# A change to a kernel

A Trainium2 kernel in raw Bass. Each change is traced through the code before it is run; then its result is given, and at the end why.

## The inputs

From the reference program:

~~~python
D_MODEL = 1024
BATCH = 1
SEQ = 512
DEPTH = 1
RMS_EPS = 1e-6
NEG_INF = -1e30
S5_WIDTH = D_MODEL // 2
S5_GROUP = 16
S5_GROUPS = S5_WIDTH // S5_GROUP
S5_STATE = 64
N_Q_HEADS = 16
N_KV_HEADS = 4
HEAD_DIM = 64
Q_PER_KV = N_Q_HEADS // N_KV_HEADS
WINDOW = 128
ATTN_BLOCK = 128
N_BUCKETS = 32
MAX_DISTANCE = 128
PEER_HEADS = 8
PEER_KEY_DIM = 128
N_SUB_KEYS = 128
N_EXPERTS = N_SUB_KEYS * N_SUB_KEYS
PEER_TOPK = 16
PEER_TOKEN_BLOCK = 128
Q_WIDTH = N_Q_HEADS * HEAD_DIM
KV_WIDTH = N_KV_HEADS * HEAD_DIM
GATE_WIDTH = 2 * D_MODEL
IN_WIDTH = S5_WIDTH + Q_WIDTH + 2 * KV_WIDTH + GATE_WIDTH
DEPTH_2 = 2
A_HEADS = 4
A_QK_DIM = 64
A_V_DIM = 2 * A_QK_DIM
B_Q_HEADS = 8
B_KV_HEADS = 2
B_HEAD_DIM = 64
BAND_BLOCK = 128
C_HEADS = 4
C_Q_RANK = 384
C_KV_RANK = 256
C_NOPE_DIM = 128
C_ROPE_DIM = 64
C_V_DIM = 128
ROPE_THETA = 10000.0
Q_BLOCK = 128
MIX_WIDTH = 512
N_BRANCH = 3
D_FF = 2816
EPS = 1e-6
NEG_INF_2 = -1e30
A_QK_COLS = A_HEADS * 2 * A_QK_DIM
def setup_inputs(seed=0):
    out = dict(first_inputs(seed))
    for name, value in second_inputs(seed + 1).items():
        if name != "x":
            out[name + "_2"] = value
    return out
def setup_inputs(seed=0):
    import zlib
    import numpy as np
    out = dict(_drawn_inputs(seed))
    spreads = {}
    factors = {'ln1_g': 7.16,
     'b_gate': 8.0,
     's5_lambda_re': 8.0,
     's5_log_step': 2.674,
     's5_b_re': 3.605,
     's5_b_im': 3.636,
     's5_c_re': 3.603,
     's5_c_im': 3.57,
     'q_norm_g': 8.0,
     'k_norm_g': 8.0,
     'rel_bias_table': 5.329,
     'attn_sinks': 8.0,
     'ln2_g': 8.0,
     'peer_w_query': 2.982,
     'peer_sub_keys': 2.987,
     'peer_u': 3.305,
     'peer_v': 2.954,
     'b_gate_2': 8.0,
     'b_sinks_2': 25.291,
     'c_q_norm_2': 8.0,
     'c_kv_norm_2': 8.0,
     'a_subln_2': 4.993,
     'ffn2_norm_2': 4.389}
    for name, (base, spread) in spreads.items():
        noise = np.random.default_rng([zlib.crc32(name.encode()), seed]).standard_normal(out[name].shape)
        drawn = base * np.exp(spread * noise) if base else spread * noise
        out[name] = __import__('jax').numpy.asarray(drawn.astype(out[name].dtype))
    for name, factor in factors.items():
        out[name] = (out[name] * factor).astype(out[name].dtype)
    return out
~~~

## The kernel

This version passes the check below. Parts that the changes do not touch are left out, as marked.

~~~python
from contextlib import ExitStack
import numpy as np
import concourse.bass as bass
from concourse import mybir
F32 = mybir.dt.float32
F32R = mybir.dt.float32r
U32 = mybir.dt.uint32
ALU = mybir.AluOpType
ACT = mybir.ActivationFunctionType
AX = mybir.AxisListType
P = 128
T = 512
D = 1024
KD = D // P
# ... lines 15 to 18 left out
S5_TILES = 16
S5_CH = 4
S5_GROUPS = 2 * S5_TILES
LAG = 8
STEPS = T // LAG
HEADS1, KV1 = 16, 4
PEER_H, TOPK, SUBK = 8, 16, 128
PICKS = PEER_H * TOPK
FF = 22
AH, BH = 4, 8
C_SCALE = 192.0 ** -0.5
# ... lines 30 to 47 left out
    "in_c": [[(0, 4), (4, 8)]] * 2 + whole(4, 8), "uq": whole(8, 3), "ukv": whole(4, 2), "uv": [[(0, 8)], [], [], []], "gate_c": whole(8, 8), "br_c": whole(8, 4),
    "out": whole(8, 8), "up2": FFN_UP, "down2": FFN_DOWN,
}
# ... lines 51 to 57 stand in the diff
        self.first = []
        self.loads = []
        for j, parts in enumerate(chunks):
            if j % share:
                self.first.append(self.first[-1])
# ... lines 63 to 76 left out
AT_1, TILES_1, CHUNKS_1 = places(STAGES_1, 0)
# ... lines 78 to 88 left out
        self.sem, self.before, self.per = sem, before, per
    def at(self, n, l, extra=0):
        if l is None:
            return n + extra
        if l is END:
            return self.before + DEPTH * self.per + n + extra
        return l * self.per + (self.before + n) + extra
# ... lines 96 to 99 left out
def build(nc, d):
    ctx = ExitStack()
    with ctx:
        base = (nc.sbuf_base + 511) // 512 * 512
        top = [base]
        def at(name, shape, dt, offset):
            return nc.alloc_sbuf_tensor_at(name, shape, dt, offset=offset)
# ... lines 107 to 127 left out
        late = top[0]
        dist_a = sb("dist_a", [P, 7 * P])
        rel_b = sb("rel_b", [P, 3 * P])
        rope_c = sb("rope_c", [P, T])
        rope_s = sb("rope_s", [P, T])
# ... lines 133 to 146 stand in the diff
            def __init__(self, start):
                self.o = start
            def __call__(self, name, shape, dt=F32):
# ... lines 150 to 180 left out
        s5_z = at("s5_z", [P, 2, S5_TILES, STEPS], F32, place(0))
# ... lines 182 to 190 left out
        grow_a = at("grow_a", [P, S5_TILES, 4 * 16], F32, place(12))
        grow_b = at("grow_b", [P, S5_TILES, 4 * 16], F32, place(14))
        to_state = at("to_state", [P, 2, S5_TILES, P], F32, place(8))
# ... lines 194 to 197 left out
        c_pow = at("c_pow", [P, 2, S5_TILES, LAG, 16], F32, place(16))
# ... lines 199 to 201 left out
        c_re = at("c_re", [P, S5_TILES, 32], F32, place(32))
        assert place(33) <= limit
        c_neg = rstd[:].rearrange("p (t c) -> p t c", c=32)
        d_col = at("d_col", [P, S5_GROUPS], F32, late + 2048)
        powers = at("powers", [P, 2, 3, S5_TILES], F32, late + 2048 + 4 * S5_GROUPS)
        a = Area(mark)
        sgh = a("sgh", [P, S5_CH, T], F32R)
        sgl = a("sgl", [P, S5_CH, T], F32R)
        gate1 = a("gate1", [P, KD, T])
        gate_s = at("gate_s", [P, KD, T], F32, base)
# ... lines 212 to 219 stand in the diff
        at_l = at("at_l", [P, 4, T], F32R, mark + 4 * T * 2)
        work1 = at("work1", [P, 2, T], F32, mark + 4 * T * 6)
        mixl1 = at("mixl1", [P, KD, T], F32R, mark + 4 * T * 8)
# ... lines 223 to 261 left out
        row_use = [row_of[:n + 1].count(r) for n, r in enumerate(row_of)]
        row_last = [max([m for m in range(n) if row_of[m] == r], default=None) for n, r in enumerate(row_of)]
        RAW_FREE = 1 + row_of.index("raw")
        ROWS_W_FREE = 1 + max(n for n, r in enumerate(row_of) if r[0] == "w" and r != "work")
        psum = ctx.enter_context(nc.psum_tensor("bank", [P, 8 * T], F32))
        bank = [psum[:, i * T:(i + 1) * T] for i in range(8)]
# ... lines 268 to 274 stand in the diff
            return Signal(ctx.enter_context(nc.semaphore(name)), before, per)
        def sem(name):
            return ctx.enter_context(nc.semaphore(name))
# ... lines 278 to 320 left out
        bias_in = sem("bias_in")
        stored = sem("stored")
        made = sem("made")
# ... lines 324 to 329 stand in the diff
        s5_powers = sem("s5_powers")
        s5_turned = sem("s5_turned")
        s5_copied = sem("s5_copied")
# ... lines 333 to 338 left out
        s5_c_powers = sem("s5_c_powers")
# ... lines 340 to 342 left out
        s5_y_in = [sem(f"s5_y_in{j}") for j in range(S5_CH)]
# ... lines 344 to 365 left out
        def whole_at(at_, j, l, extra=0):
            if at_.share > 1:
                return product.sem, product.at(done(at_.tile0, l) + j + 1, l, extra)
            return product.sem, product.at(done(at_.tile0 + at_.first[j] + len(at_.chunks[j]), l), l, extra)
# ... lines 370 to 411 left out
        def s5v(name):
            return s5c[:, S5_NAMES.index(name), :]
# ... lines 414 to 418 left out
        def _(sp):
            sp.dma_start(c1[:], d["cols1"]).then_inc(c1_loaded, 16)
            for n in range(2):
                half = slice(n * KD // 2, (n + 1) * KD // 2)
# ... lines 423 to 458 left out
            with sp.Fori(0, DEPTH) as l:
                def base_row(name, r):
                    return l * (total_rows[name] * P) + r * P
                def stage_l(stage, source):
                    a_ = AT_L[stage]
# ... lines 464 to 468 left out
                def ffn(up, down):
                    a_, r = AT_L[up], per["w8_l"]
# ... lines 471 to 476 left out
                    a_, r = AT_L[down], per["w2_l"]
# ... lines 478 to 501 left out
        @block.gpsimd
        def _(gp):
# ... lines 504 to 509 stand in the diff
            def low_half(slot, rslot, w):
                step = 2 * P
                for c0 in range(0, w, step):
                    c = slice(c0, min(c0 + step, w))
                    last = gp.tensor_tensor(wl[:, slot, c], raw[:, rslot, c], f32(wh[:, slot, c]), ALU.subtract)
                return last
            def split(n, l, nblk, extra=0, turns=0, behind_fetch=0):
# ... lines 517 to 519 left out
                if l is not None or n >= RING:
                    gp.wait_ge(product.sem, product.at(done(n + 1 - RING, l), l, extra))
# ... lines 522 to 524 left out
                gp.wait_ge(w_loaded[rslot], landed if l is None else l * (16 * TILES_L // RAWS) + landed + turns)
# ... lines 526 to 528 left out
                if behind_fetch:
                    high.then_inc(high_written.sem, 1)
                    gp.wait_ge(high_written.sem, high_written.at(behind_fetch, l))
                else:
                    gp.drain()
                low_half(slot, rslot, w).then_inc(w_split.sem, 1)
            def stage(at_, l):
                for n, (k0, k1) in enumerate(at_.loads):
                    split(at_.tile0 + n, l, k1 - k0)
            def fetch(n):
                if n == 0 or n == TOPK:
                    gp.wait_ge(p_pick, n // TOPK + 1)
                elif n % WINDOW == 0:
                    gp.wait_ge(p_pick, n // WINDOW + 2)
                if row_of[n] == "raw":
                    gp.wait_ge(w_split.sem, w_split.at(TILES_1, None))
                if row_last[n] is not None:
                    gp.wait_ge(p_mixed, row_last[n] + 1)
                elif row_of[n] == "x0":
                    gp.wait_ge(x_half_read, 1)
                elif row_of[n] in ("w1", "w3"):
                    gp.wait_ge(product.sem, product.at(TILES_1 - 2, None))
                elif row_of[n] == "w0":
                    gp.wait_ge(product.sem, product.at(TILES_1, None))
# ... lines 553 to 567 left out
            with gp.Fori(0, DEPTH) as l:
# ... lines 569 to 573 left out
                def ffn(up, down, hi):
                    a_ = AT_L[up]
# ... lines 576 to 595 left out
        def _(pe):
            def linear(at_, j, l, operand, ready=None, extra=(0, 0), share=(0, 1)):
                b, k_use = chunk_bank(at_, j)
                if share[0] == 0 and (l is not None or k_use > 0):
                    pe.wait_ge(acc_read[b].sem, acc_read[b].at(k_use, l, extra[1]))
                last = at_.chunks[j][-1][1] - 1
                for n, (k0, k1) in enumerate(at_.chunks[j]):
                    tile = at_.tile0 + at_.first[j] + n
                    slot = (tile if l is None else TILES_1 + tile) % RING
                    if share[0] == 0:
                        pe.wait_ge(w_split.sem, w_split.at(tile + 1, l, extra[0]))
                    step = (k1 - k0) // share[1] if share[1] > 1 else k1 - k0
                    for k in range(k0 + share[0] * step, k0 + (share[0] + 1) * step):
                        if ready and j == 0:
                            signal, first = ready
                            pe.wait_ge(signal.sem, signal.at(first + k + 1, l))
                        c = slice((at_.block(j) + k - k0) * P, (at_.block(j) + k - k0 + 1) * P)
                        ah, al = operand(k)
                        pe.matmul(bank[b][:], wh[:, slot, c], ah, start=k == 0, stop=False)
                        pe.matmul(bank[b][:], wh[:, slot, c], al, start=False, stop=False)
                        mm = pe.matmul(bank[b][:], wl[:, slot, c], ah, start=False, stop=k == last)
                    if share[0] == share[1] - 1:
                        mm.then_inc(product.sem, 1)
# ... lines 619 to 635 left out
            def normed(k):
# ... lines 637 to 683 left out
            def value_linear(at_, j0, l, operand):
                part = at_.chunks[j0:j0 + NB]
                first = at_.first[j0]
# ... lines 687 to 719 left out
            for j in range(2, 4):
                linear(AT_1["u"], j, None, normed)
            pe.wait_ge(loaded, LOADS)
            wait_turn(None)
            pe.matmul(turn[0:HEADS1, 0:3 * P], tabs[:, 0:HEADS1], tabs[:, HEADS1:], start=True, stop=True).then_inc(turned.sem, 1)
# ... lines 725 to 738 stand in the diff
                                   (c_re, c_neg)[ri][:, t, :], start=ri == 0, stop=ri == 1)
                if t == S5_TILES - 1:
# ... lines 741 to 746 stand in the diff
                for t in range(8 * half, 8 * half + 8):
                    for ri in range(2):
                        for h in range(2):
                            mm = pe.matmul(in_banks[half][ri][64 * h:64 * h + 64, t % 8 * STEPS:(t % 8 + 1) * STEPS],
                                           to_state[:, ri, t, 64 * h:64 * h + 64], u_step[:, 2 * t + h, :], start=True, stop=True)
                mm.then_inc(s5_in, 1)
            def step_out(t):
                if t == 0:
                    pe.wait_ge(s5_lagged, 16 * (LAG - 1))
                    pe.wait_ge(s5_in_read, 2)
                    pe.wait_ge(s5_state, 1)
                    pe.wait_ge(s5_c_powers, 1)
# ... lines 759 to 762 left out
                for ri in range(2):
                    for h in range(2):
                        r = 64 * h
                        mm = pe.matmul(out_banks[t // 8][h][:, cols], c_pow[r:r + 64, ri, t, :, :].rearrange("p a c -> p (a c)"),
                                       s5_h[r:r + 64, ri, t, :], start=False, stop=ri == 1)
# ... lines 768 to 781 stand in the diff
                        m = OUT_WITH.index(i) * KD + n
                        for t in range(m * S5_TILES // (3 * KD), (m + 1) * S5_TILES // (3 * KD)):
                            step_out(t)
                else:
                    linear(AT_1[stage], jj, None, normed)
                if i in TURN_AFTER:
                    if i == TURN_AFTER[0]:
                        pe.wait_ge(s5_powers, 1)
                        pe.wait_ge(turn_read.sem, turn_read.at(1, None))
# ... lines 791 to 796 stand in the diff
                pe.wait_ge(qk_square, j + 1)
                if j < 8:
                    for qb in range(NB):
                        c = HEADS1 * qb + 2 * j
                        mm = pe.matmul(score[0][:, c:c + 2], qk_work[j % 2][:, qb * P:(qb + 1) * P], halves[:, 0:P:64], start=True, stop=True)
# ... lines 802 to 821 left out
            s0, pairs = 0, HEADS1 * NB // 2
# ... lines 823 to 944 left out
            for q in range(WINDOWS):
                tc, part = divmod(q, 4)
# ... lines 947 to 953 left out
                for n in range(q * WINDOW, (q + 1) * WINDOW):
                    first, last = n % PICKS == 0, n % PICKS == PICKS - 1
# ... lines 956 to 1013 left out
                pe.wait_ge(turn_read.sem, turn_read.at(use["turn"], l))
                pe.wait_ge(total_read.sem, total_read.at(use["total"], l))
# ... lines 1016 to 1073 left out
                pe.wait_ge(total_read.sem, total_read.at(use["total"], l))
# ... lines 1075 to 1082 left out
                        pe.wait_ge(turn_read.sem, turn_read.at(use["turn"], l))
# ... lines 1084 to 1126 left out
        def _(act):
# ... lines 1128 to 1145 left out
                act.wait_ge(summed.sem, summed.at(use.next("total"), l))
# ... lines 1147 to 1164 left out
                act.wait_ge(summed.sem, summed.at(use.next("total"), l))
                inverse_root(rstd[:], total[:], D).then_inc(total_read.sem, 1)
            def token_root(l):
                act.wait_ge(turned.sem, turned.at(use.next("turn"), l))
# ... lines 1169 to 1175 left out
            def batch(norms, banks, l, source, ready, width, hi):
# ... lines 1177 to 1185 left out
                for tiles_ in norms:
                    root = batch_work[tiles_[0]]
                    act.activation(root, root, ACT.Exp, scale=-0.5).then_inc(group_root.sem, 1)
# ... lines 1189 to 1197 left out
            def copy_turn(dst, l, src=None):
                act.wait_ge(turned.sem, turned.at(use.next("turn"), l))
                act.activation(dst, turn[:] if src is None else src, ACT.Copy).then_inc(turn_read.sem, 1)
            def gate(at_, j, l, dst, bias):
                act.wait_ge(*whole_at(at_, j, l))
                b, _k = chunk_bank(at_, j)
                act.activation(dst, bank[b][:], ACT.Tanh, bias=bias, scale=0.5).then_inc(acc_read[b].sem, 1)
            def scan_step():
                act.wait_ge(c1_loaded, 16)
                act.activation(s5v("step"), c1[:, 32:48], ACT.Exp).then_inc(s5_act, 1)
            def scan_decay():
                act.wait_ge(s5_sin, 1)
                act.activation(s5v("mag"), s5v("lrs"), ACT.Exp).then_inc(s5_act, 1)
            def scan_turns():
                act.wait_ge(s5_sin, 2)
                act.activation(s5v("sin"), s5v("r"), ACT.Sin).then_inc(s5_act, 1)
                act.activation(s5v("cos"), s5v("rc"), ACT.Sin).then_inc(s5_act, 1)
# ... lines 1215 to 1223 left out
            for j in range(S5_CH):
# ... lines 1225 to 1229 left out
                act.dma_start(d["u_scratch"][j * P:(j + 1) * P, :], u1[:, j, :]).then_inc(s5_u_out, 16)
            act.wait_ge(loaded, LOADS)
            act.wait_ge(xn_ready.sem, xn_ready.at(KD, None))
            act.activation(c_neg, c_im[:], ACT.Copy, scale=-1.0).then_inc(s5_neg, 1)
            def read_beside(i):
                stage, jj = BESIDE_S5[i]
                if stage == "gate_s":
                    gate(AT_1["gate_s"], jj, None, gate_s[:, jj, :], cs[:, jj:jj + 1])
                    return
                dst = {"q": q1[:, jj, :], "k": q1[:, (8 + jj) % 10, :], "v": work[:, 2 + jj % 2, :]}[stage]
                b, _k = chunk_bank(AT_1[stage], jj)
                act.wait_ge(*whole_at(AT_1[stage], jj, None))
                act.activation(dst, bank[b][:], ACT.Copy).then_inc(acc_read[b].sem, 1)
# ... lines 1243 to 1258 stand in the diff
                part = y_step[:, 16 * half:16 * half + 16, :].rearrange("p (t h) n -> p h t n", h=2)
                for h in range(2):
                    act.activation(part[:, h, :, :], out_banks[half][h][:].rearrange("p (t n) -> p t n", n=STEPS), ACT.Gelu).then_inc(s5_gelu, 1)
            def store_steps(half):
                act.wait_ge(s5_gelu, 2 * half + 2)
                gs = slice(16 * half, 16 * half + 16)
                for a_ in range(LAG):
                    act.dma_start(steps_y[a_][:, gs, :], y_step[16 * a_:16 * a_ + 16, gs, :]).then_inc(s5_y_out, 16)
            def load_features(half):
                act.wait_ge(s5_y_out, 16 * LAG * (half + 1))
                for j in (2 * half, 2 * half + 1):
                    act.dma_start(y_feat[:, j, :], d["y_scratch"][j * P:(j + 1) * P, :]).then_inc(s5_y_in[j], 16)
            for i in range(len(BESIDE_S5)):
# ... lines 1272 to 1285 left out
                if i == 0:
                    load_steps()
                    act.wait_ge(brow_ready, 1)
                    act.dma_start(d["bias_rows"].rearrange("h (q m) -> h q m", q=P),
                                  brow.unsqueeze(1).to_broadcast([HEADS1, P, 3 * P])).then_inc(bias_out, 16)
                if i in TURN_AFTER:
# ... lines 1292 to 1299 stand in the diff
                act.wait_ge(*read_at(AT_1["q" if j < 8 else "k"], j if j < 8 else j - 8, None))
                if j >= 2:
                    act.wait_ge(qk_sum, j - 1)
                act.activation(qk_work[j % 2], q1[:, j, :], ACT.Square).then_inc(qk_square, 1)
            def query_root():
                act.wait_ge(qk_sum, 8)
                act.activation(q_rms[:], score[0][:, 0:HEADS1 * NB], ACT.Sqrt, bias=eps[:], scale=1.0 / 64).then_inc(qk_root, 1)
            def key_root(j):
                act.wait_ge(qk_sum, j + 1)
                act.activation(qk_work[2 + j % 2], score[(j + 1) % 2][:], ACT.Sqrt, bias=eps[:], scale=1.0 / 64).then_inc(qk_root, 1)
            for j in range(2):
                head_squares(j)
            for j in range(4):
# ... lines 1313 to 1316 left out
                act.activation(work[:, j % 2, :], bank[b][:], ACT.Tanh, scale=0.5).then_inc(acc_read[b].sem, 1)
# ... lines 1318 to 1321 left out
                    head_squares(2 * j + 2 + n)
            query_root()
            for j in range(8, 10):
# ... lines 1325 to 1338 stand in the diff
                            p_ = p_tile_1(i)[:, (2 * n + (g == 0 and n == 0)) * P:(2 * n + 2) * P]
                            act.activation(p_, p_, ACT.Exp, bias=stat[:, c + n:c + n + 1], accum_out=stat[:, 8 + c + n:9 + c + n])
                        act.activation(stat[:, 16 + c:18 + c], stat[:, c:c + 2], ACT.Exp,
                                       bias=c1[:, 48 + h:49 + h]).then_inc(exp_ready.sem, 1)
# ... lines 1343 to 1348 left out
            for k in range(KD):
                gain2 = c1[:, C1["ln2"] + k:C1["ln2"] + k + 1]
                high_and_square(k, None, gain2, read_at(AT_1["out"], k, None), False)
                act.activation(xn[:, k, :], x[:, k, :], ACT.Copy, scale=gain2).then_inc(scaled_x, 1)
            act.wait_ge(summed.sem, summed.at(use.next("total"), None))
            act.activation(token_rms[:], total[:, 0:NB], ACT.Sqrt, bias=eps[:], scale=1.0 / D).then_inc(total_read.sem, 1)
# ... lines 1355 to 1375 left out
            for q in range(WINDOWS):
# ... lines 1377 to 1382 left out
                for g, size in enumerate(sizes):
# ... lines 1384 to 1390 left out
                    for n in range(n0, n0 + size):
                        if n >= DIAGS:
                            act.wait_ge(p_mixed, n - DIAGS + 1)
                        act.activation(diag[:, n % DIAGS, :], ident[:], ACT.Copy, scale=weight[:, n:n + 1]).then_inc(p_diag, 1)
# ... lines 1395 to 1407 left out
            with act.Fori(0, DEPTH) as l:
# ... lines 1409 to 1423 left out
                def ffn(up, down, following):
                    root(l)
                    at_ = AT_L[up]
                    first = 0 if up == "up1" else FF
# ... lines 1428 to 1462 left out
                batch(BATCH_A, BANKS_A, l, lambda k: oraw[:, k, :], lambda k: (total_read.sem, total_read.at(use["total"] - 3 + k, l)),
                      [P] * AH, lambda k: oh[:, k, :])
# ... lines 1465 to 1467 left out
                for s in range(items_b + 5):
# ... lines 1469 to 1473 left out
                    if s < items_b and s % 2 == 0:
                        act.wait_ge(max_ready.sem, max_ready.at(16 + s // 2 + 1, l))
                        for i in (s, s + 1):
# ... lines 1477 to 1480 left out
                            act.activation(stat[:, 16 + i % 4:17 + i % 4], stat[:, i % 4:i % 4 + 1], ACT.Exp,
                                           bias=lc[:, LC["sink"] + h:LC["sink"] + h + 1]).then_inc(exp_ready.sem, 1)
# ... lines 1483 to 1512 left out
                for s in range(18):
                    if s < 16:
                        act.wait_ge(max_ready.sem, max_ready.at(32 + s + 1, l))
                        act.activation(work[:, s % 4, :], score[s % 2][:], ACT.Exp, bias=stat[:, s % 4:s % 4 + 1],
                                                    scale=C_SCALE, accum_out=stat[:, 8 + s % 4:9 + s % 4]).then_inc(exp_ready.sem, 1)
# ... lines 1518 to 1543 left out
        def _(dve):
# ... lines 1545 to 1554 left out
            def norm(n, l, src, gain, emit):
                first = use["xn"]
# ... lines 1557 to 1560 left out
                            dve.wait_ge(total_read.sem, total_read.at(use.next("total"), l))
# ... lines 1562 to 1569 left out
            def batch(norms, l, full, gain, hi, lo):
                first = use["xn"]
# ... lines 1572 to 1611 left out
            def normalise(t, l, slot, w, sink):
                dve.wait_ge(exp_ready.sem, exp_ready.at(t + 1, l))
                s_, r_ = stat[:, 8 + slot:9 + slot], stat[:, 24 + slot:25 + slot]
# ... lines 1615 to 1631 left out
            MAGIC, TURN = 12582912.0, 2 * np.pi
            TURN_HI = 6.28125
            dve.tensor_scalar(s5v("kk"), s5v("ths"), 1.0 / TURN, MAGIC, ALU.mult, ALU.add)
            settle()
            dve.tensor_scalar(s5v("kk"), s5v("kk"), -MAGIC, None, ALU.add)
# ... lines 1637 to 1647 left out
            nr, rden, cr, ci, kk = (s5v(n_) for n_ in ("nr", "rden", "cr", "ci", "kk"))
# ... lines 1649 to 1671 left out
            for k in range(2):
                p_, q_ = powers[:, 0, k, :], powers[:, 1, k, :]
# ... lines 1674 to 1683 left out
            wide = [P, S5_TILES, 16]
# ... lines 1685 to 1692 left out
            def grow(k, src, dst, w, temps, ops):
                p_, q_ = (powers[:, ri, k, :].unsqueeze(2).to_broadcast([P, S5_TILES, w]) for ri in range(2))
                ta, tb = (t_[:, :, 0:w] for t_ in temps)
                dve.tensor_tensor(dst[0], src[0], p_, ALU.mult)
                dve.tensor_tensor(ta, src[1], q_, ALU.mult)
                dve.tensor_tensor(dst[1], src[1], p_, ALU.mult)
                dve.tensor_tensor(tb, src[0], q_, ALU.mult)
                settle()
                dve.tensor_tensor(dst[0], dst[0], ta, ops[0])
                dve.tensor_tensor(dst[1], dst[1], tb, ops[1])
                settle()
            def lags(t_, a_, b_):
                return [t_[:, ri, :, a_:b_, :].rearrange("p t j c -> p t (j c)") for ri in range(2)]
            for k, (a_, b_, c_) in enumerate(((6, 7, 8), (4, 6, 8), (0, 4, 8))):
                grow(k, lags(b_pow, b_, c_), lags(b_pow, a_, b_), 16 * (b_ - a_), (grow_a, grow_b), (ALU.subtract, ALU.add))
            dve.memset(stat[:, 62:63], 0.0).then_inc(s5_powers, 1)
            dve.wait_ge(loaded, LOADS)
            dve.wait_ge(turned.sem, turned.at(use.next("turn"), None))
# ... lines 1711 to 1745 stand in the diff
                dve.tensor_tensor(kk, kk, kk, ALU.mult)
                settle()
            dve.tensor_copy(s5_decay[:], kk.unsqueeze(2).to_broadcast([P, S5_TILES, STEPS]))
# ... lines 1749 to 1752 left out
            dve.tensor_tensor(diagonal, d_col[96:P, :].unsqueeze(2).to_broadcast(grid),
                              ident[96:P, P - 16:P].unsqueeze(1).to_broadcast(grid), ALU.mult)
            settle()
            dve.wait_ge(s5_lags, 1)
            lag_0 = lagged[:, :, LAG - 1, :]
            summed_lags = turn.rearrange("p (g c) -> p g c", c=16)
            dve.tensor_copy(lag_0[0:96], summed_lags[0:96])
# ... lines 1760 to 1765 stand in the diff
                c_, s_, z0, z1 = (flat(t_) for t_ in (start_c[:, tiles_, :], start_s[:, tiles_, :], s5_z[:, 0, tiles_, :], s5_z[:, 1, tiles_, :]))
                b0, b1 = in_banks[half]
                dve.wait_ge(s5_in, half + 1)
                dve.tensor_tensor(z0, c_, b0[:], ALU.mult)
                dve.tensor_tensor(z1, s_, b0[:], ALU.mult)
                dve.tensor_tensor(work[:, 0, :], s_, b1[:], ALU.mult)
                dve.tensor_tensor(work[:, 1, :], c_, b1[:], ALU.mult).then_inc(s5_in_read, 1)
# ... lines 1773 to 1781 left out
            c_, s_ = start_c[:, :, 0:STEPS - 1], start_s[:, :, 0:STEPS - 1]
# ... lines 1783 to 1786 left out
            dve.tensor_tensor(t0, s_, z3, ALU.mult)
            dve.tensor_tensor(h_im, s_, z2, ALU.mult)
            dve.tensor_tensor(t1, c_, z3, ALU.mult)
            settle()
            dve.tensor_tensor(h_re, h_re, t0, ALU.add)
# ... lines 1792 to 1814 stand in the diff
                split(y_feat[:, j, :], yh[:, j, :], yl[:, j, :]).then_inc(op_ready.sem, 1)
                settle()
            def key_norm(j):
# ... lines 1818 to 1822 left out
            for j in range(4):
                dve.wait_ge(*read_at(AT_1["glu"], 2 * j + 1, None))
                t_ = work[:, 2 + j % 2, :]
                if j == 0:
                    dve.wait_ge(turn_read.sem, turn_read.at(3, None))
                readout(AT_1["glu"], 2 * j, None,
                        lambda ps, t_=t_, j=j: dve.scalar_tensor_tensor(t_, work[:, j % 2, :], 1.0, ps, ALU.add, ALU.mult))
                settle()
                split(t_, sgh[:, j, :], sgl[:, j, :], 0.5).then_inc(op_ready.sem, 1)
# ... lines 1832 to 1837 left out
            for j in range(8):
                dve.wait_ge(*read_at(AT_1["gate_s"], j, None))
                readout(AT_1["br_s"], j, None,
                        lambda ps, j=j: dve.scalar_tensor_tensor(by_lag(mix1[:, j, :]), by_lag(gate_s[:, j, :]), 1.0,
# ... lines 1842 to 1846 left out
            pairs = HEADS1 * NB // 2
            s0 = 0
            dve.wait_ge(bias_in, 16)
            for t in range(pairs // 2 + 3):
                if t < pairs // 2:
                    c = 4 * (t % 2)
                    for i in (2 * t, 2 * t + 1):
# ... lines 1854 to 1856 left out
                        for n in range(2):
                            k0 = P if g == 0 and n == 0 else 2 * n * P
                            q_ = HEADS1 * (2 * g + n) + h
# ... lines 1860 to 1876 left out
                    dve.wait_ge(summed.sem, summed.at(use.next("total"), None))
                    split(total[:], q1h[:, (t - 4) // 2, :], attended_low((t - 4) // 2)).then_inc(total_read.sem, 1)
                if 1 <= t < pairs // 2 + 1:
# ... lines 1880 to 1886 left out
                    for i in (2 * t - 2, 2 * t - 1):
                        g = item_1(i)[1]
                        for n in range(2):
                            p_ = p_tile_1(i)[:, (2 * n + (g == 0 and n == 0)) * P:(2 * n + 2) * P]
                            ins = dve.tensor_scalar(p_, p_, r_[:, 2 * (i % 2) + n:2 * (i % 2) + n + 1], None, ALU.mult)
                        ins.then_inc(prob_ready.sem, 1)
            for j in range(8):
                dve.wait_ge(*read_at(AT_1["gate_a"], j, None))
                readout(AT_1["br_a"], j, None,
                        lambda ps, j=j: dve.scalar_tensor_tensor(work[:, 2 + j % 2, :], gate1[:, j, :], 1.0, ps, ALU.add, ALU.mult))
# ... lines 1897 to 1905 left out
            dve.wait_ge(total_read.sem, total_read.at(use.next("total"), None))
# ... lines 1907 to 1981 left out
            def add_block(tc):
                dve.wait_ge(p_turn, tc + 1)
                for h in range(2):
                    part = x[:, 4 * h:4 * h + 4, tc * P:(tc + 1) * P]
# ... lines 1986 to 2028 left out
            for half in range(2):
                dve.wait_ge(p_turn, NB + half)
                for k in range(4 * half, 4 * half + 4):
                    c = PEER_OUT + k
                    part = x[:, k, (NB - 1) * P:NB * P]
# ... lines 2034 to 2039 left out
            with dve.Fori(0, DEPTH) as l:
                use = Counter()
                def rstd_ready():
                    dve.wait_ge(total_read.sem, total_read.at(use.next("total"), l))
# ... lines 2044 to 2049 left out
                def ffn(up, down, gain):
# ... lines 2051 to 2055 left out
                    with dve.Fori(0, 11) as i:
                        for p in range(2):
                            a_, h_ = work[:, p, :], work[:, 2 + p, :]
# ... lines 2059 to 2071 left out
                def branch(br, first):
                    for j in range(8):
                        dve.wait_ge(gate_ready.sem, gate_ready.at("abc".index(br) * KD + j + 1, l))
                        g_ = gates[:, j, :]
                        if first:
                            readout(AT_L[f"br_{br}"], j, l,
                                    lambda ps, j=j, g_=g_: dve.scalar_tensor_tensor(mix[:, j, :], g_, 1.0, ps, ALU.add, ALU.mult))
# ... lines 2079 to 2106 left out
                    dve.wait_ge(summed.sem, summed.at(use.next("total"), l))
# ... lines 2108 to 2131 left out
                for s in range(2):
                    q_, k_ = lc[:, a0 + 128 * s:a0 + 128 * s + 64], lc[:, a0 + 128 * s + 64:a0 + 128 * s + 128]
# ... lines 2134 to 2147 left out
                for s in range(18):
                    if s < 16:
                        h, qb = divmod(s, NB)
                        w0 = (2 * s) % 4
                        bias = dist_a[:, (3 - qb) * P:(3 - qb) * P + T]
# ... lines 2153 to 2173 left out
                        dve.wait_ge(summed.sem, summed.at(use.next("total"), l))
# ... lines 2175 to 2192 left out
                for t in range(items_b // 2 + 3):
# ... lines 2194 to 2211 left out
                    if 1 <= t < items_b // 2 + 1:
# ... lines 2213 to 2219 left out
                        for i in (2 * t - 2, 2 * t - 1):
                            lo_, hi_ = keys_b(i)
                            p_ = p_tile_b(i)[:, 0:(hi_ - lo_) * P]
# ... lines 2223 to 2284 left out
LC = {"ffn1": 0, "mix": 8, "ffn2": 16, "b_gate": 24, "subln": 48, "cq": 49, "ckv": 52, "sink": 54, "lam_init": 62, "rest": 63, "lam": 64}
# ... lines 2286 to 2298 left out
def layout(i):
# ... lines 2300 to 2320 left out
    for ri, (bn, cn) in enumerate((("s5_b_re", "s5_c_re"), ("s5_b_im", "s5_c_im"))):
        bv, cv = g(bn)[0], g(cn)[0].transpose(0, 2, 1)
        for half in range(2):
            r, ch = slice(64 * half, 64 * half + 64), slice(16 * half, 16 * half + 16)
# ... lines 2325 to 2340 left out
    pairs = np.arange(2 * FF * P).reshape(2, FF, P).transpose(1, 0, 2).reshape(-1)
# ... lines 2342 to 2382 left out
def kernel(**inputs):
# ... lines 2384 to 2389 left out
    flat = nc.dram_tensor("bias_scratch", (HEADS1, P * 3 * P), F32, kind="Internal").ap()
# ... lines 2391 to 2396 left out
~~~

## The check

Each version is built for the chip and then run in the instruction-level simulator with its race detector on. The run must end, and the outputs must be finite and agree with the reference within bounds. A version can fail by a data race, a semaphore race, a deadlock, NaN or inf, wrong values, a read of memory that it has not written, or a refusal by the build. The simulator fills memory that was never written with NaN and refuses most reads of bytes that still belong to an earlier tile.

## Change 1, to the kernel above

~~~diff
--- before.py
+++ after.py
@@ -51,7 +51,7 @@
 FFN_HI = 2 * FF + 8 * len(W2_PARTS) - RING
 HI_STAGES = ("in_b", "in_c", "ukv", "uv", "out")
 BESIDE_S5 = [("q", j) for j in range(8)] + [("k", j) for j in range(2)] + [("v", j) for j in range(2)] + [("gate_s", j) for j in range(8)]
-TURN_AFTER, LAGS_WITH, IN_WITH, OUT_WITH = (2, 3), (4, 5), 6, (15, 16, 17)
+TURN_AFTER, LAGS_WITH, IN_AFTER, SHIFT_AFTER, OUT_WITH = (2, 3), 3, 5, (5, 6), (15, 16, 17)
 class Place:
     def __init__(self, tile0, chunk0, chunks, share):
         self.tile0, self.chunk0, self.chunks, self.share = tile0, chunk0, chunks, share
@@ -133,14 +133,14 @@
         stat = sb("stat", [P, 64])
         rstd = sb("rstd", [P, T])
         small = sb("small", [P, 8])
-        tick, eps, warm = small[:, 0:4], small[:, 4:5], small[:, 5:6]
+        tick, eps, warm, quarter = small[:, 0:4], small[:, 4:5], small[:, 5:6], small[:, 6:7]
         iota = sb("iota", [P, TOPK])
         sk = at("sk", [P, PEER_H, SUBK], F32, late + 4 * 10 * P)
         halves = at("halves", [P, P], F32, late + 4 * 7 * P)
         q_rms = at("q_rms", [P, HEADS1 * NB], F32, late + 4 * 8 * P)
         q_scale = at("q_scale", [P, HEADS1 * NB], F32, late + 4 * 8 * P + 256)
         s5c = at("s5c", [P, 14, S5_TILES], F32, late)
-        turns = at("turns", [P, 2, 9, S5_TILES], F32, late + 4 * 14 * S5_TILES)
+        steps = at("steps", [P, STEPS], F32, late + 4 * 14 * S5_TILES)
         region = (top[0] + 511) // 512 * 512
         limit = nc.sbuf_usable_end
         class Area:
@@ -212,8 +212,7 @@
         start_c = at("start_c", [P, S5_TILES, STEPS], F32, base + 4 * 4 * T)
         start_s = at("start_s", [P, S5_TILES, STEPS], F32, base + 4 * 6 * T)
         s5_decay = at("s5_decay", [P, S5_TILES, STEPS], F32, base + 4 * 2 * T)
-        start_a = at("start_a", [P, S5_TILES, STEPS // 2], F32, base)
-        start_b = at("start_b", [P, S5_TILES, STEPS // 2], F32, base + 4 * T)
+        angle = at("angle", [P, S5_TILES, STEPS], F32, base)
         qk_work = [qk_tiles[:, n, :] for n in range(4)]
         mix1 = at("mix1", [P, KD, T], F32, a.o)
         q1h = at("q1h", [P, 12, T], F32R, region)
@@ -268,7 +267,7 @@
         duo = [psum[:, 2 * i * T:2 * (i + 1) * T] for i in (0, 1)]
         summing = psum[:, 6 * T:8 * T]
         score, turn, total = bank[4:6], bank[6], bank[7]
-        four = (turn, total, score[0], score[1])
+        turn_banks = (turn, total, score[0], score[1], total, score[0], score[1], total)
         in_banks = ((score[0], score[1]), (total, turn))
         out_banks = ((turn, total), (score[0], score[1]))
         def sig(name, before, per):
@@ -324,6 +323,7 @@
         s5_sin = sem("s5_sin")
         s5_act = sem("s5_act")
         s5_zero = sem("s5_zero")
+        s5_steps = sem("s5_steps")
         s5_neg = sem("s5_neg")
         s5_u_out = sem("s5_u_out")
         s5_u_in = sem("s5_u_in")
@@ -504,6 +504,8 @@
             gp.memset(ones[:], 1.0).then_inc(made, 1)
             gp.memset(tick[:], 0.0).then_inc(made, 1)
             gp.memset(eps[:], EPS).then_inc(made, 1)
+            gp.memset(quarter[:], float(np.pi / 2))
+            gp.iota(steps[:], [[1, STEPS]], base=0, channel_multiplier=0, allow_small_or_imprecise_dtypes=True).then_inc(s5_steps, 1)
             gp.iota(iota[:], [[1, TOPK]], base=0, channel_multiplier=0, allow_small_or_imprecise_dtypes=True)
             gp.memset(lagged[:, :, 0:LAG - 1, :], 0.0).then_inc(s5_zero, 1)
             gp.wait_ge(made, 3)
@@ -725,14 +727,14 @@
             def turn_powers(n):
                 ri, q = divmod(n, 4)
                 if n >= 4:
-                    pe.wait_ge(s5_copied, n - 3)
+                    pe.wait_ge(s5_copied, max(4, n - 2))
                 for t in range(4 * q, 4 * q + 4):
-                    mm = pe.transpose(four[n % 4][:, t % 4 * P:(t % 4 + 1) * P],
+                    mm = pe.transpose(turn_banks[n][:, t % 4 * P:(t % 4 + 1) * P],
                                       b_pow[:, ri, t, :, :].rearrange("p j c -> p (j c)"), ident[:])
                 mm.then_inc(s5_turned, 1)
             def lag_matrix(t):
                 if t == 0:
-                    pe.wait_ge(s5_copied, 8)
+                    pe.wait_ge(s5_copied, 1)
                     pe.wait_ge(s5_neg, 1)
                 for ri in range(2):
                     mm = pe.matmul(turn[:, t * 32:(t + 1) * 32], b_pow[:, ri, t, :, :].rearrange("p j c -> p (j c)"),
@@ -741,6 +743,7 @@
                     mm.then_inc(s5_lags, 1)
             def steps_in(half):
                 if half == 0:
+                    pe.wait_ge(s5_copied, 8)
                     pe.wait_ge(s5_u_in, 16 * LAG)
                 else:
                     pe.wait_ge(s5_lag_read, 1)
@@ -768,14 +771,11 @@
                 if t % 8 == 7:
                     mm.then_inc(s5_out, 1)
             for i, (stage, jj) in enumerate(BESIDE_S5):
-                if i in LAGS_WITH:
+                if i == LAGS_WITH:
                     for n in range(KD):
                         linear(AT_1[stage], jj, None, normed, share=(n, KD))
-                        lag_matrix(LAGS_WITH.index(i) * KD + n)
-                elif i == IN_WITH:
-                    for half in range(2):
-                        steps_in(half)
-                        linear(AT_1[stage], jj, None, normed, share=(half, 2))
+                        lag_matrix(2 * n)
+                        lag_matrix(2 * n + 1)
                 elif i in OUT_WITH:
                     for n in range(KD):
                         linear(AT_1[stage], jj, None, normed, share=(n, KD))
@@ -791,6 +791,9 @@
                         pe.wait_ge(total_read.sem, total_read.at(1, None))
                     for n in range(4):
                         turn_powers(4 * TURN_AFTER.index(i) + n)
+                if i == IN_AFTER:
+                    steps_in(0)
+                    steps_in(1)
             pe.wait_ge(s5_gelu, 4)
             values(2, None, lambda f: work[:, 2 + f, :], AT_1["v"], 0)
             def head_sums(j):
@@ -1243,16 +1246,20 @@
             def copy_powers(n):
                 ri, q = divmod(n, 4)
                 act.wait_ge(s5_turned, n + 1)
-                act.activation(to_state[:, ri, 4 * q:4 * q + 4, :].rearrange("p t s -> p (t s)"), four[n % 4][:],
+                act.activation(to_state[:, ri, 4 * q:4 * q + 4, :].rearrange("p t s -> p (t s)"), turn_banks[n][:],
                                ACT.Copy).then_inc(s5_copied, 1)
             def load_steps():
                 act.wait_ge(s5_u_out, 16 * S5_CH)
                 for a_ in range(LAG):
                     act.dma_start(u_step[16 * a_:16 * a_ + 16, :, :], steps_u[a_]).then_inc(s5_u_in, 16)
-            def shift_lags():
+            def start_turns():
+                act.wait_ge(s5_sin, 3)
+                act.activation(start_s[:], angle[:], ACT.Sin, scale=-6.283185)
+                act.activation(start_c[:], start_c[:], ACT.Sin, bias=quarter[:], scale=-6.283185).then_inc(s5_act, 1)
+            def shift_lags(part):
                 act.wait_ge(s5_zero, 1)
                 act.wait_ge(s5_lag_read, 1)
-                for a_ in range(LAG - 1):
+                for a_ in ((0, 1, 2), (3, 4, 5, 6))[part]:
                     act.dma_start(lagged[0:16 * (a_ + 1), :, a_, :], lagged[16 * (LAG - 1 - a_):P, :, LAG - 1, :]).then_inc(s5_lagged, 16)
             def gelu_steps(half):
                 act.wait_ge(s5_out, half + 1)
@@ -1292,8 +1299,10 @@
                     act.wait_ge(s5_neg, 1)
                     for n in range(4):
                         copy_powers(4 * TURN_AFTER.index(i) + n)
-                if i == IN_WITH:
-                    shift_lags()
+                    if i == TURN_AFTER[0]:
+                        start_turns()
+                if i in SHIFT_AFTER:
+                    shift_lags(SHIFT_AFTER.index(i))
             for f in range(2):
                 copy_turn(v1[:, :, f * P:(f + 1) * P], None, turn[:].rearrange("p (b e) -> p b e", b=NB))
             def head_squares(j):
@@ -1325,14 +1334,18 @@
                 key_root(j)
             act.wait_ge(*whole_at(AT_1["br_s"], 7, None))
             pairs = HEADS1 * NB // 2
-            for j in range(pairs + 5):
-                if 4 <= j < pairs + 4:
-                    i = j - 4
+            def copy_probs(i):
+                if 0 <= i < pairs:
                     lo = (1 - item_1(i)[1]) * P
                     copy_turn(pt1[:, i % 2, lo:T], None, turn[:, lo:T])
+            for j in range(pairs + 5):
+                if j % 2 == 0 or j >= pairs:
+                    copy_probs(j - 4)
                 if j < pairs and j % 2 == 0:
                     act.wait_ge(max_ready.sem, max_ready.at(j // 2 + 1, None))
                     for i in (j, j + 1):
+                        if i > j:
+                            copy_probs(j - 3)
                         h, g = item_1(i)
                         c = 2 * (i % 4)
                         for n in range(2):
@@ -1711,35 +1724,17 @@
             dve.tensor_tensor(brow, turn[0:HEADS1, 0:3 * P], nmask[:], ALU.add).then_inc(turn_read.sem, 1)
             settle()
             dve.memset(stat[:, 62:63], 0.0).then_inc(brow_ready, 1)
-            dve.tensor_copy(turns[:, 0, 0, :], s5v("cos"))
-            dve.tensor_copy(turns[:, 1, 0, :], s5v("sin"))
-            settle()
-            for k in range(8):
-                c_, s_ = turns[:, 0, k, :], turns[:, 1, k, :]
-                dve.tensor_tensor(nr, c_, c_, ALU.mult)
-                dve.tensor_tensor(kk, s_, s_, ALU.mult)
-                dve.scalar_tensor_tensor(turns[:, 1, k + 1, :], c_, 2.0, s_, ALU.mult, ALU.mult)
-                settle()
-                dve.tensor_tensor(turns[:, 0, k + 1, :], nr, kk, ALU.subtract)
-                settle()
-            dve.memset(start_c[:, :, 0:1], 1.0)
-            dve.memset(start_s[:, :, 0:1], 0.0)
-            settle()
-            first = LAG.bit_length() - 1
-            for k in range(STEPS.bit_length() - 1):
-                n = 1 << k
-                bc = turns[:, 0, first + k, :].unsqueeze(2).to_broadcast([P, S5_TILES, n])
-                bs = turns[:, 1, first + k, :].unsqueeze(2).to_broadcast([P, S5_TILES, n])
-                oc, os_, nc_, ns = start_c[:, :, 0:n], start_s[:, :, 0:n], start_c[:, :, n:2 * n], start_s[:, :, n:2 * n]
-                ta, tb = start_a[:, :, 0:n], start_b[:, :, 0:n]
-                dve.tensor_tensor(nc_, oc, bc, ALU.mult)
-                dve.tensor_tensor(ta, os_, bs, ALU.mult)
-                dve.tensor_tensor(ns, os_, bc, ALU.mult)
-                dve.tensor_tensor(tb, oc, bs, ALU.mult)
-                settle()
-                dve.tensor_tensor(nc_, nc_, ta, ALU.subtract)
-                dve.tensor_tensor(ns, ns, tb, ALU.add)
-                settle()
+            dve.wait_ge(s5_steps, 1)
+            dve.tensor_scalar(kk, s5v("r"), LAG / TURN, None, ALU.mult)
+            settle()
+            wide = [P, S5_TILES, STEPS]
+            dve.tensor_tensor(angle[:], kk.unsqueeze(2).to_broadcast(wide), steps[:].unsqueeze(1).to_broadcast(wide), ALU.mult)
+            settle()
+            dve.tensor_scalar(start_c[:], angle[:], MAGIC, None, ALU.add)
+            settle()
+            dve.scalar_tensor_tensor(angle[:], start_c[:], -MAGIC, angle[:], ALU.add, ALU.subtract)
+            settle()
+            dve.scalar_tensor_tensor(start_c[:], angle[:], -1.0, angle[:], ALU.mult, ALU.max).then_inc(s5_sin, 1)
             dve.tensor_tensor(kk, s5v("mag"), s5v("mag"), ALU.mult)
             settle()
             for k in range(2):
@@ -1760,6 +1755,26 @@
             dve.tensor_tensor(lag_0[96:P], summed_lags[96:P], diagonal, ALU.add)
             settle()
             dve.memset(stat[:, 62:63], 0.0).then_inc(s5_lag_read, 1)
+            temps = s5_z[:, 0, :, :], s5_z[:, 1, :, :]
+            dve.wait_ge(s5_turned, 8)
+            dve.wait_ge(s5_u_out, 16 * S5_CH)
+            for half in range(2):
+                r, ch = slice(64 * half, 64 * half + 64), slice(16 * half, 16 * half + 16)
+                p_, q_ = (powers[r, ri, 0, :].unsqueeze(2).to_broadcast([64, S5_TILES, 16]) for ri in range(2))
+                ta, tb = (t_[r, :, 0:16] for t_ in temps)
+                d0, d1 = (c_pow[r, ri, :, 0, :] for ri in range(2))
+                dve.tensor_tensor(d0, c_re[r, :, ch], p_, ALU.mult)
+                dve.tensor_tensor(ta, c_neg[r, :, ch], q_, ALU.mult)
+                dve.tensor_tensor(d1, c_neg[r, :, ch], p_, ALU.mult)
+                dve.tensor_tensor(tb, c_re[r, :, ch], q_, ALU.mult)
+                settle()
+                dve.tensor_tensor(d0, d0, ta, ALU.add)
+                dve.tensor_tensor(d1, d1, tb, ALU.subtract)
+            settle()
+            for k, (a_, b_) in enumerate(((0, 1), (0, 2), (0, 4))):
+                grow(k, lags(c_pow, a_, b_), lags(c_pow, b_, 2 * b_), 16 * b_, temps, (ALU.add, ALU.subtract))
+            dve.memset(stat[:, 62:63], 0.0).then_inc(s5_c_powers, 1)
+            dve.wait_ge(s5_act, 5)
             flat = lambda t_: t_.rearrange("p t n -> p (t n)")
             for half in range(2):
                 tiles_ = slice(8 * half, 8 * half + 8)
@@ -1792,23 +1807,6 @@
             dve.tensor_tensor(h_im, h_im, t1, ALU.subtract)
             settle()
             dve.memset(stat[:, 62:63], 0.0).then_inc(s5_state, 1)
-            temps = s5_z[:, 0, :, :], s5_z[:, 1, :, :]
-            for half in range(2):
-                r, ch = slice(64 * half, 64 * half + 64), slice(16 * half, 16 * half + 16)
-                p_, q_ = (powers[r, ri, 0, :].unsqueeze(2).to_broadcast([64, S5_TILES, 16]) for ri in range(2))
-                ta, tb = (t_[r, :, 0:16] for t_ in temps)
-                d0, d1 = (c_pow[r, ri, :, 0, :] for ri in range(2))
-                dve.tensor_tensor(d0, c_re[r, :, ch], p_, ALU.mult)
-                dve.tensor_tensor(ta, c_neg[r, :, ch], q_, ALU.mult)
-                dve.tensor_tensor(d1, c_neg[r, :, ch], p_, ALU.mult)
-                dve.tensor_tensor(tb, c_re[r, :, ch], q_, ALU.mult)
-                settle()
-                dve.tensor_tensor(d0, d0, ta, ALU.add)
-                dve.tensor_tensor(d1, d1, tb, ALU.subtract)
-            settle()
-            for k, (a_, b_) in enumerate(((0, 1), (0, 2), (0, 4))):
-                grow(k, lags(c_pow, a_, b_), lags(c_pow, b_, 2 * b_), 16 * b_, temps, (ALU.add, ALU.subtract))
-            dve.memset(stat[:, 62:63], 0.0).then_inc(s5_c_powers, 1)
             dve.wait_ge(s5_out, 2)
             for j in range(S5_CH):
                 dve.wait_ge(s5_y_in[j], 16)
~~~

### Trace

1. Hunks in order.
 - Constants: `LAGS_WITH` becomes 3, `IN_AFTER` 5, `SHIFT_AFTER` (5, 6); `IN_WITH` goes.
 - SBUF: `quarter` takes column 6 of `small`; `steps` [P,64] replaces `turns` at `late + 896`; `angle` replaces `start_a`/`start_b` at `base`.
 - PSUM: `four` becomes the eight-entry `turn_banks`.
 - Pool: semaphore `s5_steps`, a memset of `quarter`, an iota into `steps`.
 - PE: the waits of `turn_powers`, `lag_matrix` and `steps_in`, and where they are called.
 - ACT: `start_turns`, `shift_lags` in two parts, `copy_probs` moved.
 - DVE: start angles by rounding instead of doubling; `c_pow` built before the scan, with waits on `s5_turned`, `s5_u_out` and `s5_act`.

2. Space. `steps` is 64*4 = 256 bytes, at late+896 to late+1152; `turns` took 2*9*16*4 = 1152 bytes there, up to late+2048, where `d_col` starts. `angle` is 16*64*4 = 4096 bytes, exactly the two 2048-byte areas it replaces; `s5_decay` starts at base+4096. Nothing grows.

3. Who writes `quarter` and `steps` before they are read? Pool runs the memset, then `gp.iota(steps...).then_inc(s5_steps, 1)`. DVE waits `s5_steps` 1 before the angle product. ACT reads `quarter` after `s5_sin` 3, which DVE raises after that wait. Only the iota increments, but the Trainium skill gives each Q7 core strict FIFO order and an instruction completes only when all eight cores have signalled, so the iota's completion covers the memset. `made` still counts its own three increments.

4. Arithmetic. `kk` = r*8/TURN is turns per step; `angle` = kk*n, below about 252 turns. Adding 1.5*2^23 rounds to an integer; `(start_c - MAGIC) - angle` is minus the fraction, in [-0.5, 0.5]. Sin with scale -6.283185 gives the sine of the angle, argument at most 3.1415925. `start_c` = max(-angle, angle) is its magnitude, and sin(pi/2 - 2 pi |f|) is the cosine, argument within ±pi/2. At n=0 this gives 0 and 1, as the removed memsets did. The fp32 error near 252 turns is of order 1e-5 turns, about 1e-4 radian. Eight squarings of a rounded pair also amplified their error, so the size is comparable. That `s5v("r")` is not reused in between lies in left-out lines.

5. Do the counts of `s5_sin` and `s5_act` agree? `scan_decay` waits `s5_sin` 1, `scan_turns` 2, and the new increment makes 3. `s5_act` gets 1, 2, then 3 and 4, then 5 from the cosine. DVE waits 5. The sine write has no increment, but precedes the cosine on ACT, a strict FIFO queue whose increments fire at completion, so 5 covers both. `start_c` is rewritten in place by ACT after DVE's final write, and DVE does not touch it until 5.

6. Banks of the transposes. n=0..3 use turn, total, score0, score1; n=4..7 total, score0, score1, total.
 - n=4, 5, 6 wait `s5_copied` max(4, n-2) = 4: all of the first four are copied.
 - n=7 waits 5: the copy of n=4 out of `total`.
 - `lag_matrix(0)` waits 1: the copy of n=0 out of `turn`, and n=4..7 never name `turn`.

 While DVE reads `turn` for `lag_0`, PE and ACT work in other banks. The copy side indexes `turn_banks[n]` as well. No same-bank overlap is left here.

7. Lags. At i=3 n runs 0..7 with `lag_matrix(2n)` and `(2n+1)`: t = 0,1, then 2,3, last 14,15, and t=15 increments `s5_lags`. `b_pow` was covered by `s5_powers` at i=2 and `c_neg` by `s5_neg`. `turn` was freed by `turn_read` 1.

8. `steps_in` after i=5. Half 0 writes score0/score1 and reads `to_state`; `s5_copied` 8 now stands here and covers both. Half 1 writes total and turn: copies 4 and 7 are within 8, and `s5_lag_read` covers DVE's read of `turn`. The old wait of `lag_matrix` on 8 has thus been moved to its need. `step_out` keeps `s5_in_read` 2, state, c_powers and lagged.

9. Can this wait in a circle? After i=2 PE transposes 0..3; ACT copies them, then waits `s5_sin` 3. DVE reaches it after the bias-row matmul, issued before PE's loop, and `s5_steps`, so it needs nothing from later ACT work. PE at i=3 needs copy 0. DVE then waits `s5_lags`, met by i=3, and later `s5_turned` 8, met after ACT's copy 4. ACT at i=5 waits `s5_lag_read`, raised by DVE before `s5_turned` is awaited. `s5_u_out` comes from DMAs issued before ACT's loop. No cycle among the printed lines.

10. Shifts: part 0 has a_=0,1,2 and part 1 has 3..6, seven DMAs, 112 increments, equal to `16 * (LAG - 1)`. All sources are the LAG-1 plane, written before `s5_lag_read`.

11. Early `c_pow`. At 2048 bytes per place, it covers places 16 to 24, and `s5_z` 0 to 4. Does building it early overwrite live data? Its declaration partners are left out, but `s5_turned` 8 together with the earlier `s5_lags` ends every printed PE read of `b_pow`. The `s5_u_out` 64 wait ends the DMA reads of `u1` before `s5_z` is used as scratch: four DMAs, full count. `c_neg` is ordered through `s5_neg` to PE to `s5_lags`. `grow` needs at most w = 64 columns, equal to STEPS. It ends in `settle()` before the increment, and the scan overwrites `s5_z` afterwards on DVE.

12. Two things remain unseen: the homes of `t0`, `t1`, `z2`, `z3`, and ACT's wait before `gate_s` overwrites `s5_decay` and `start_c` (lines 1272 to 1285). Were that wait on `s5_c_powers`, it would no longer imply a finished scan; `s5_state` would still imply it. The printed lines do not settle this.

13. `copy_probs`, pairs = 32. j=0, 2: indices below 0 are skipped. j=4: copy 0, exp 4, copy 1, exp 5. j=16: copies 12 and 13. j=30: 26 and 27. j=32..35: 28..31; j=36 gives 32, skipped. Each once, in rising order, so the `turn` counter is unchanged. Can copy j-3 before exp j+1 block? Its probabilities come from DVE iteration j/2-1, which precedes the `max_ready` j/2+1 already awaited; the PE transpose needs copy j-4, just done. Slot `i % 2` is still guarded by `turned`. No new cycle is visible.

14. Operands: the broadcast product has both inputs and its output in SBUF from partition 0; `quarter` is a [P,1] bias; iota and memset run on Pool in SBUF. All legal by the Trainium skill.

15. Weighing: no certain fault was found. The riskiest new access is the early write of `c_pow` and of the `s5_z` scratch, closed by `dve.wait_ge(s5_turned, 8)` and `dve.wait_ge(s5_u_out, 16 * S5_CH)`. The residue is an unseen alias or wait, which would be a race. The forecast is a pass.

Verdict before the run: it passes the check (chance of passing: 80 in 100).

### Result

The version passed the check. It also gave the right result on a Trainium2 chip.

## Why change 1 passed

A near version failed with a data race:

~~~text
RaceCondition: Single-core race (core 0)
WRITE(grow_a_107) without proper synchronization with prior op WRITE(to_state_109) which is Activation instruction #53, but this WRITE is only synchronized with Activation instructions through #52.
Prior Instruction I-15104 : ACT Activation wait:S[s5_turned]>=6 out=[dt.float32@to_state_109_set+2560:[[4096, 128], [1, 512]]] in=[dt.float32@bank_set+2048:[[4096, 128], [1, 512]], 0, 1, 0] func=ActivationFunctionType.Copy  update:S[s5_copied]++1
[cut]
~~~

From that version to this one:

~~~diff
--- before.py
+++ after.py
@@ -1756,6 +1756,7 @@
             settle()
             dve.memset(stat[:, 62:63], 0.0).then_inc(s5_lag_read, 1)
-            temps = grow_a, grow_b
+            temps = s5_z[:, 0, :, :], s5_z[:, 1, :, :]
             dve.wait_ge(s5_turned, 8)
+            dve.wait_ge(s5_u_out, 16 * S5_CH)
             for half in range(2):
                 r, ch = slice(64 * half, 64 * half + 64), slice(16 * half, 16 * half + 16)
~~~

The easiest place to break is the scratch for building `c_pow`, which DVE now writes before it waits for `steps_in`. The line that keeps it right is `temps = s5_z[:, 0, :, :], s5_z[:, 1, :, :]`.

The code's declarations decide it. `to_state` starts at `place(8)` and fills 2\*16\*128\*4 = 16384 bytes; `grow_a` and `grow_b`, 4096 bytes each, start at `place(12)` and `place(14)`. With 2048 bytes per place (inferred), they cover the `ri` = 1 half of `to_state`, while `s5_z` covers places 0 to 4.

The near version's message fits. The Activation waits `s5_turned` >= 6, so it is copy n = 5, and its offset 2560 equals (16 + 4)\*128 elements, inside `grow_a`. `dve.wait_ge(s5_turned, 8)` proves the transposes finished, not the copies. PE waited `s5_copied` 5 before n = 7, so only copies 0 to 4 were known done; #52 is likely n = 4.

PE also still had to read `to_state` in `steps_in`, and no printed wait holds DVE's scratch writes until those reads are done; wrong values there are likely (not run).

`dve.wait_ge(s5_u_out, 16 * S5_CH)` likely keeps `s5_z` off bytes the `u1` stores still read; that alias is not printed, and the message does not test it.

The trace in hindsight. Step 11 decided it: `s5_z` at places 0 to 4 and `c_pow` at 16 to 24. It left one comparison unmade, that the scratch must miss `to_state` at places 8 to 16, and credited the waits alone. Step 6's count, n = 7 waiting for five copies, is what bounds the near version's ordering.

Rested on left-out lines: step 4's `s5v("r")`, step 11's `u1` alias, step 12's `t0` to `z3` and the wait before `gate_s`, and step 13's PE transpose order. The simulator pass shows no race or wrong value from these; the right result on the chip is a separate run and agrees.

To carry over. When a block using scratch is moved earlier, compare the scratch's byte range with every buffer live at the new point, and check that each wait covers the last writer and reader of those bytes: a count of finished transposes does not show that the copies out of PSUM are done.
